# A change to a kernel

A Trainium2 kernel in Tile for eight cores. Each change is traced through the code before it is run; then its result is given, and at the end why.

## The inputs

From the reference program:

~~~python
D_MODEL = 1024
BATCH = 1
SEQ = 256
DEPTH = 2
DEC_BATCH = 1
DEC_SEQ = 512
PAST_LEN = 128
F32 = jnp.float32
NORM_EPS = 1e-6
HEAD_DIM = 64
ROT_DIM = HEAD_DIM // 4
ROPE_THETA = 500000.0
A_PATTERNS = ((128, 1), (512, 4), (2048, 16))
A_GROUPS = len(A_PATTERNS)
A_HEADS = 6
A_WIDTH = A_HEADS * HEAD_DIM
A_QKV = A_GROUPS * A_WIDTH
B_HEADS = 4
B_HEAD_DIM = 128
B_WIDTH = B_HEADS * B_HEAD_DIM
B_CONV = 3
B_CHUNK = 64
C_HEADS = 4
C_QK_DIM = HEAD_DIM
C_V_DIM = 2 * C_QK_DIM
C_QK_WIDTH = C_HEADS * 2 * C_QK_DIM
C_WIDTH = C_HEADS * C_V_DIM
C_QBLK = 128
N_BRANCH = 3
BRANCH_WIDTH = A_WIDTH + B_WIDTH + C_WIDTH
D_FF = -(-8 * D_MODEL // (3 * 256)) * 256
IN_SPLITS = (A_QKV, A_QKV, A_QKV, B_WIDTH, B_WIDTH, B_WIDTH, 4 * B_HEADS,
             C_QK_WIDTH, C_QK_WIDTH, C_WIDTH, N_BRANCH * D_MODEL)
IN_COLS = sum(IN_SPLITS)
IN_OFFSETS = tuple(int(v) for v in np.cumsum(IN_SPLITS)[:-1])
kernel_name = "hybrid_dilated_mlstm_diffattn_encoder"
def setup_float32(seed: int = 0) -> dict:
    key = jax.random.key(0)
    ks = jax.random.split(key, 24)
    def nrm(k, shape, scale):
        return jax.random.normal(k, shape, F32) * scale
    def gain(k, shape):
        return 1.0 + 0.05 * jax.random.normal(k, shape, F32)
    forget_mask = jnp.array([0.0, 1.0, 0.0, 1.0], F32)[None, :, None]
    forget_init = jnp.linspace(3.0, 6.0, B_HEADS, dtype=F32)[None, None, :]
    return {
        "x_prompt": nrm(ks[0], (BATCH, SEQ, D_MODEL), 1.0),
        "x_sample": nrm(ks[1], (DEC_BATCH, DEC_SEQ, D_MODEL), 1.0),
        "norm1_g": gain(ks[2], (DEPTH, D_MODEL)),
        "w_in": nrm(ks[3], (DEPTH, D_MODEL, IN_COLS), D_MODEL ** -0.5),
        "a_qn_g": gain(ks[4], (DEPTH, HEAD_DIM)),
        "a_kn_g": gain(ks[5], (DEPTH, HEAD_DIM)),
        "b_conv_w": nrm(ks[6], (DEPTH, B_CONV, B_WIDTH), B_CONV ** -0.5),
        "b_conv_b": nrm(ks[7], (DEPTH, B_WIDTH), 0.02),
        "b_wq": nrm(ks[8], (DEPTH, B_HEADS, B_HEAD_DIM, B_HEAD_DIM), B_HEAD_DIM ** -0.5),
        "b_wk": nrm(ks[9], (DEPTH, B_HEADS, B_HEAD_DIM, B_HEAD_DIM), B_HEAD_DIM ** -0.5),
        "b_gate_bias": nrm(ks[10], (DEPTH, 4, B_HEADS), 0.1) + forget_mask * forget_init,
        "b_hn_g": gain(ks[11], (DEPTH, B_WIDTH)),
        "c_qn_g": gain(ks[12], (DEPTH, C_QK_DIM)),
        "c_kn_g": gain(ks[13], (DEPTH, C_QK_DIM)),
        "c_lambda": nrm(ks[14], (DEPTH, 4, C_QK_DIM), 0.1),
        "c_hn_g": gain(ks[15], (DEPTH, C_V_DIM)),
        "w_branch": nrm(ks[16], (DEPTH, BRANCH_WIDTH, D_MODEL), B_WIDTH ** -0.5),
        "w_out": nrm(ks[17], (DEPTH, D_MODEL, D_MODEL), D_MODEL ** -0.5),
        "norm2_g": gain(ks[18], (DEPTH, D_MODEL)),
        "w_ffn_in": nrm(ks[19], (DEPTH, D_MODEL, 2 * D_FF), D_MODEL ** -0.5),
        "w_ffn_out": nrm(ks[20], (DEPTH, D_FF, D_MODEL), D_FF ** -0.5),
    }
def setup_float32(seed=0):
    import zlib
    import numpy as np
    out = dict(_drawn_inputs(seed))
    spreads = {}
    factors = {'a_qn_g': 8.0, 'a_kn_g': 8.0}
    for name, (base, spread) in spreads.items():
        noise = np.random.default_rng([zlib.crc32(name.encode()), seed]).standard_normal(out[name].shape)
        drawn = base * np.exp(spread * noise) if base else spread * noise
        out[name] = jnp.asarray(drawn.astype(out[name].dtype))
    for name, factor in factors.items():
        out[name] = (out[name] * factor).astype(out[name].dtype)
    return out
def setup_inputs():
    return {k: jnp.asarray(v).astype(jnp.bfloat16) for k, v in setup_float32(0).items()}
~~~

## The kernel

This version passes the check below. Parts that the changes do not touch are left out, as marked.

~~~python
import math
import ml_dtypes
import numpy as np
import concourse.bass as bass
from concourse import mybir
BF = mybir.dt.bfloat16
HF = mybir.dt.float16
F32 = mybir.dt.float32
AF = mybir.ActivationFunctionType
ALU = mybir.AluOpType
AX = mybir.AxisListType
EPS = 1e-6
NEG = -1e30
DEPTH = 2
SEC_T1, SEC_T2, SEC_T3, SEC_CQ, SEC_CK, SEC_BC, SEC_BO, SEC_VN, SEC_VC = 0, 128, 256, 384, 512, 640, 768, 896, 1232
NW = 1360
CLAMP = 1e18
def input_shard_spec():
    return {}
def _consts():
    c = {}
    i = np.arange(128)
# ... lines 23 to 50 left out
    C = np.ones((64, 768))
    S = np.zeros((64, 768))
# ... lines 53 to 56 left out
    C = np.concatenate([C, C], 0)
    S = np.concatenate([S, S], 0)
# ... lines 59 to 72 left out
    ch = np.concatenate([c[n] for n in half], 1).astype(np.float16)
# ... lines 74 to 91 left out
def kernel(tc, ins, outs):
# ... lines 93 to 103 left out
    with ExitStack() as es:
# ... lines 105 to 107 left out
        sp = es.enter_context(tc.sbuf_pool(name="sp", bufs=1))
        wk = es.enter_context(tc.sbuf_pool(name="wk", bufs=2))
        bw = es.enter_context(tc.sbuf_pool(name="bw", bufs=7))
        f2 = es.enter_context(tc.sbuf_pool(name="f2", bufs=6))
        f3 = es.enter_context(tc.sbuf_pool(name="f3", bufs=3))
# ... lines 113 to 118 left out
        def PR():
            return pr.tile([128, 512], F32, name="prt")
        def PN():
            return pn.tile([128, 512], F32, name="pnt")
        def PA():
            return pa.tile([128, 512], F32, name="pat")
        def PV():
            return pv_.tile([128, 512], F32, name="pvt")
        CH = ((0, 512), (512, 768))
        cb = sp.tile([128, cb_np.shape[1]], BF, name="cb")
        ch = sp.tile([128, ch_np.shape[1]], HF, name="ch")
        cf = sp.tile([128, 512], F32, name="cf")
        ct = sp.tile([128, 2560], BF, name="ct")
        def K(n):
            o, w = coff[n]
            return (ch if n in ("I", "BLK", "ROT", "CT", "ST") else cb)[:, o : o + w]
        identf, trif, trib, onef = cf[:, 0:128], cf[:, 128:256], cf[:, 256:384], cf[:, 384:512]
        xT = sp.tile([128, 2, 8, 48], F32, name="xT")
        XG = sp.tile([128, 8, 768], HF, name="XG")
        XN = sp.tile([128, 8, 768], HF, name="XN")
# ... lines 139 to 144 left out
        rows = sp.tile([32, 128], BF, name="rows")
        rows2 = sp.tile([22, 128], BF, name="rows2")
# ... lines 147 to 159 left out
        grow = sp.tile([128, 2, 16], BF, name="grow")
        lamr = sp.tile([128, 2, 256], BF, name="lamr")
# ... lines 162 to 166 left out
        prm = sp.tile([128, 56], F32, name="prm")
        ps = PA()
        psb = ps.bitcast(BF)
        ibf = sp.tile([54, 54], BF, name="ibf")
        nc.vector.tensor_copy(ibf[:], K("I")[0:54, 0:54])
        nc.tensor.transpose(psb[:, 0:32], rows[0:32, :], ibf[0:32, 0:32])
        nc.vector.tensor_copy(prm[:, 0:32], psb[:, 0:32])
        def n1g(l):
            return prm[:, l * 8 : l * 8 + 8]
        def n2g(l):
            return prm[:, 16 + l * 8 : 24 + l * 8]
        def gcol(l, i):
            return prm[:, 32 + 2 * i + l : 33 + 2 * i + l]
        def bcf(l, i):
            o = (42 + 3 * l + i) if i < 3 else {3: 48, 4: 50, 5: 52, 6: 54}[i] + l
            return prm[:, o : o + 1]
        epsc = sp.tile([128, 4], F32, name="epsc")
        nc.vector.memset(epsc[:, 0:1], EPS)
        nc.vector.memset(epsc[:, 1:2], -math.log(8.0))
        nc.vector.memset(epsc[0:64, 2:3], -math.log(8.0))
        nc.vector.memset(epsc[64:128, 2:3], 0.0)
        nc.vector.memset(epsc[:, 3:4], 0.0)
        eps = epsc[:, 0:1]
        lam = sp.tile([128, 2], F32, name="lam")
        chg = sp.tile([128, 2], F32, name="chg")
        nc.scalar.preload_act_table_set("natural_log_exp_and_others")
        wi = wp.tile([128, 8, NW], BF, name="wi")
        wbq = wp.tile([128, 2, 128], BF, name="wbq")
        rg = es.enter_context(tc.sbuf_pool(name="rg", bufs=7))
        def chunk():
            return rg.tile([128, 4096], BF, name="ring")
        def load_in(l):
            W = ins["w_in"][l].rearrange("(k p) c -> p k c", p=128)
            def ld(dst, off, n, base):
                nc.sync.dma_start(out=wi[:, :, dst : dst + n], in_=W[:, :, bass.ds(base + off, n)])
            def small():
                nc.sync.dma_start(out=wbq[:, 0, :], in_=ins["b_wq"][l, bass.ds(hh, 1), :, :].rearrange("a d e -> (a d) e"))
                nc.sync.dma_start(out=wbq[:, 1, :], in_=ins["b_wk"][l, bass.ds(hh, 1), :, :].rearrange("a d e -> (a d) e"))
# ... lines 205 to 226 left out
        def load_gate(l, hold=None):
            W = ins["w_in"][l].rearrange("(k p) c -> p k c", p=128)
            for j in range(6):
                t = chunk()
                v = t[:].rearrange("p (k c) -> p k c", k=8)
                d = nc.sync.dma_start(out=v, in_=W[:, :, 6544 + j * 512 : 6544 + j * 512 + 512])
                if hold is not None:
                    tc.add_manual_dep(d.ins, hold, mybir.DependencyInfo(mybir.DependencyClass.Sync, mybir.DependencyReason.DATA), reason="hold")
                wts["g", j] = v
        def load_branch(l):
            Wb = ins["w_branch"][l]
            V = Wb[0:384, :].rearrange("(k p) c -> p k c", p=128)
# ... lines 239 to 243 left out
            V = Wb[384:1408, :].rearrange("(k p) c -> p k c", p=128)
# ... lines 245 to 250 left out
        def load_out(l):
            V = ins["w_out"][l].rearrange("(k p) c -> p k c", p=128)
            for j in range(2):
                t = chunk()
                v = t[:].rearrange("p (k c) -> p k c", c=1024)
                nc.sync.dma_start(out=v, in_=V[:, 4 * j : 4 * j + 4, :])
                for h in range(4):
                    wts["o", j * 4 + h] = v[:, h, :]
        def load_ffn(l):
            V = ins["w_ffn_in"][l].rearrange("(k p) c -> p k c", p=128)
# ... lines 261 to 265 left out
            U = ins["w_ffn_out"][l]
# ... lines 267 to 271 left out
        GROUP = [list(range(8))]
        def bcast(out_ap, in_ap, **kw):
            with tc.collective(replica_groups=GROUP, shared_outs=[out_ap], sems=1) as cc:
                (recv,) = cc.sems
                inc = cc.remote_dma_broadcast_einops(out_ap, in_ap, remote_sem=recv, **kw)
                cc.wait_inc(recv, inc, acquire=[out_ap])
        xnT = sp.tile([128, 2, 8, 48], HF, name="xnT")
        xTk = xT[:].rearrange("p h k c -> p k h c")
        XNf = XN[:].rearrange("p k f -> p (k f)")
        pTb = sp.tile([128, 8, 192], BF, name="pTb")
        SO = sp.tile([128, 8, 192], HF, name="SO")
        nc.gpsimd.memset(SO[:], 0.0)
        V0 = sp.tile([128, 6, 128], HF, name="V0")
        V12 = sp.tile([128, 6, 2, 128], HF, name="V12")
        VBC = sp.tile([128, 6, 2, 130], HF, name="VBC")
# ... lines 287 to 289 left out
        cpad = sp.tile([128, 772], HF, name="cpad")
        nc.gpsimd.memset(cpad[:], 0.0)
        nMa = sp.tile([128, 768], BF, name="nMa")
        nMb = sp.tile([128, 768], BF, name="nMb")
        nc.gpsimd.memset(nMa[:], 0.0)
        nc.gpsimd.memset(nMb[:], 0.0)
        q0z = sp.tile([128, 768], HF, name="q0z")
        q1z = sp.tile([128, 768], HF, name="q1z")
        q2z = sp.tile([128, 768], HF, name="q2z")
        k2z = sp.tile([128, 768], HF, name="k2z")
        qCz = sp.tile([128, 2, 384], HF, name="qCz")
# ... lines 301 to 305 left out
        cumz = sp.tile([128, 2, 6], F32, name="cumz")
        nc.gpsimd.memset(cumz[:], 0.0)
        xb = f3.tile([128, 768], F32, name="f3k").bitcast(BF)[0:96, 0:1024]
        def rms_T(gt, h):
            xg = f3.tile([128, 768], F32, name="f3k")[:, 0:384].rearrange("p (k t) -> p k t", k=8)
            ps = PA()
            sq = bw.tile([128, 512], HF, name="bfw").bitcast(BF)[:, 0:384].rearrange("p (k t) -> p k t", k=8)
            nc.scalar.activation(sq, xT[:, h, :, :], AF.Square)
            nc.gpsimd.tensor_tensor(xg, xT[:, h, :, :], gt.unsqueeze(2).to_broadcast([128, 8, 48]), op=ALU.mult)
            for k in range(8):
                lo = nc.tensor.matmul(ps[:, 0:48], K("ONE"), sq[:, k, :], start=(k == 0), stop=(k == 7))
            r = f2.tile([128, 512], F32, name="f2k")[:, 0:48]
            nc.scalar.activation(r, ps[:, 0:48], AF.Ln, scale=1.0 / 1024, bias=eps)
            nc.scalar.activation(r, r, AF.Exp, scale=-0.5)
            for k0 in range(0, 8, 4) if h == 0 else (0,):
                k1 = k0 + 4 if h == 0 else 8
                nc.vector.tensor_tensor(xnT[:, h, k0:k1, :], xg[:, k0:k1, :], r.unsqueeze(1).to_broadcast([128, k1 - k0, 48]), op=ALU.mult)
            return lo
        def keep_warm(n, after, PP=None, src=None):
            if n == 0:
                return after
            with tc.issue_after(after.ins):
                ps = (PP or PV)()
                for _ in range(n):
                    mm_ = nc.tensor.matmul(ps[:, 0 : 512 if src is None else 384], K("IB") if src is None else K("I"), cb[:, 0:512] if src is None else src[:, 0:384], start=True, stop=True)
            return mm_
        def xgh(h):
            return XGf[:, h * 3072 : h * 3072 + 3072].rearrange("p (r f) -> p r f", r=8)
        def ag(h):
            bcast(xgh(h), xnT[:, h, :, :].rearrange("p k t -> p (k t)"), repeat="R p f -> S p R f")
        def sigmoid_from(dst, src, shape, neg_bias=None):
            e = f2.tile([128, 512], F32, name="f2k")
            ev = e[0 : shape[0], 0 : shape[1]]
            if neg_bias is None:
                nc.scalar.activation(ev, src, AF.Exp, scale=-1.0)
            else:
                nc.scalar.activation(ev, src, AF.Exp, scale=-1.0, bias=neg_bias)
            nc.vector.tensor_scalar(ev, ev, CLAMP, None, op0=ALU.min)
            nc.scalar.activation(ev, ev, AF.Ln, bias=1.0)
            return nc.scalar.activation(dst, ev, AF.Exp, scale=-1.0)
        def local_norm():
            g = n1g(0)
            st = wk.tile([128, 6], F32, name="stl")
            xns = {}
            order = (0, 1, 4, 5, 2, 3)
            for it, t in enumerate(order):
                junk = f2.tile([128, 512], F32, name="f2k").bitcast(BF)[:, :]
# ... lines 353 to 356 left out
                if t in (1, 3, 5):
                    ss = st[:, t - 1 : t + 1]
                    nc.scalar.activation(ss, ss, AF.Ln, scale=1.0 / 1024, bias=eps)
                    nc.scalar.activation(ss, ss, AF.Exp, scale=-0.5)
                    for u_ in (t - 1, t):
                        xn = f2.tile([128, 512], F32, name="f2k").bitcast(HF)[:, :]
                        nc.vector.tensor_scalar(xn, xa[:, u_, :], st[:, u_ : u_ + 1], None, op0=ALU.mult)
                        xns[u_] = xn
                    if t == 3:
                        lastp = keep_warm(6, lastp, PA, ch)
                    for k4 in range(2):
                        ps = PR() if k4 == 0 else PN()
                        psb = ps.bitcast(HF)
                        for kk in range(4):
                            for j in range(2):
                                k = k4 * 4 + kk
                                lastp = nc.tensor.transpose(psb[:, kk * 256 + j * 128 : kk * 256 + j * 128 + 128], xns[t - 1 + j][:, k * 128 : k * 128 + 128], K("I"))
                        dst = XN[:, k4 * 4 : k4 * 4 + 4, (t - 1) * 128 : (t + 1) * 128]
                        if k4 == 1:
# ... lines 376 to 380 left out
        def own_xn():
            for t in range(2):
                nc.scalar.activation(xnT[:, t, :, 0:16], XN[:, :, bass.ds(pid * 16 + (512 + t * 128), 16)], AF.Copy)
                nc.scalar.activation(xnT[:, t, :, 16:48], XN[:, :, bass.ds(pid * 32 + t * 256, 32)], AF.Copy)
        for l in range(DEPTH):
            sig = w1.tile([128, 24, 96], HF, name="sig")
            def gates(js, PP):
                for j in js:
                    ps = PP()
                    for mm in range(4):
                        for k in range(8):
                            nc.tensor.matmul(ps[:, mm * 96 : mm * 96 + 96], wts["g", j][:, k, mm * 128 : mm * 128 + 128], xnT[:, :, k, :], start=(k == 0), stop=(k == 7))
                    sigmoid_from(sig[:, j * 4 : j * 4 + 4, :].rearrange("p k t -> p (k t)"), ps[:, 0:384], (128, 384))
# ... lines 394 to 413 left out
            def proj(sec, h):
                ps = PR()
                for k in range(8):
                    nc.tensor.matmul(ps[:, 0:256], wi[:, k, sec : sec + 128], XN[:, k, h * 256 : h * 256 + 256], start=(k == 0), stop=(k == 7))
                for k in range(8):
                    nc.tensor.matmul(ps[:, 256:384], wi[:, k, sec : sec + 128], XN[:, k, 512 + h * 128 : 640 + h * 128], start=(k == 0), stop=(k == 7))
                return ps
            def pieces(h):
                return ((0, 256, h * 256), (256, 384, 512 + h * 128))
            def proj_half(sec):
                ps = PR()
                for k in range(8):
                    nc.tensor.matmul(ps[:, 0:256], wi[:, k, sec : sec + 128], XN[:, k, bass.ds(th * 256, 256)], start=(k == 0), stop=(k == 7))
                for k in range(8):
                    mmi = nc.tensor.matmul(ps[:, 256:384], wi[:, k, sec : sec + 128], XN[:, k, bass.ds(512 + th * 128, 128)], start=(k == 0), stop=(k == 7))
                return [(ps, 0, 384, mmi)]
            def qk_norm(ps, gi, ebias, C, S, pcs, dsts):
                n = 384
                sq = bw.tile([128, 512], HF, name="bfw").bitcast(BF)
                raw = bw.tile([128, 512], HF, name="bfw")
# ... lines 434 to 440 left out
                r = f2.tile([128, 512], F32, name="f2k")
                nc.scalar.activation(r[:, 0:n], sps[:, 0:n], AF.Ln, bias=eps)
                nc.scalar.activation(r[:, 0:n], r[:, 0:n], AF.Exp, scale=-0.5, bias=ebias)
                ta = bw.tile([128, 512], HF, name="bfw")
                tb = bw.tile([128, 512], HF, name="bfw")
# ... lines 446 to 453 left out
            CT_, ST_ = K("CT"), K("ST")
            k01 = w1.tile([128, 768], HF, name="k01")
            kC = w1.tile([128, 768], HF, name="kC")
            def qk(sec, gi, ebias, h, dsts):
                qk_norm(proj(sec, h), gi, ebias, CT_[:, h * 384 : h * 384 + 384], ST_[:, h * 384 : h * 384 + 384], pieces(h), dsts)
            def t1(h):
                qk(SEC_T1, 0, epsc[:, 1:2], h, [(q0z[0:64, :], 0, 64), (q1z[64:128, :], 64, 128)])
            def t2(h):
                qk(SEC_T2, 1, epsc[:, 3:4], h, [(k01[:], 0, 128)])
            def t3(h):
                qk(SEC_T3, 2, epsc[:, 2:3], h, [(q2z[64:128, :], 0, 64), (k2z[64:128, :], 64, 128)])
            def ck(h):
                qk(SEC_CK, 4, epsc[:, 3:4], h, [(kC[:], 0, 128)])
            def bc(h):
                ps = proj(SEC_BC, h)
                nc.vector.tensor_copy(cpad[:, 1 + h * 256 : 257 + h * 256], ps[:, 0:256])
                nc.vector.tensor_copy(cpad[:, 515 + h * 128 : 643 + h * 128], ps[:, 256:384])
            G = w1.tile([128, 6, 16], F32, name="G")
            def vnat(ts):
                for t in ts:
                    ps = PV()
                    for k in range(8):
                        lt = XN[:, k, t * 128 : t * 128 + 128]
                        nc.tensor.matmul(ps[:, 0:336], lt, wi[:, k, SEC_VN : SEC_VN + 336], start=(k == 0), stop=(k == 7))
                    nc.scalar.activation(V0[:, t, 0:64], ps[:, 0:64], AF.Copy)
                    nc.vector.tensor_copy(VBC[:, t, :, 0:128], ps[:, 64:320].rearrange("p (a b) -> p a b", a=2))
                    nc.vector.tensor_tensor(G[:, t, :], ps[:, 320:336], grow[:, l, :], op=ALU.add)
# ... lines 481 to 489 left out
            dg = w1.tile([128, 3, 128], HF, name="dg")
            for j in range(3):
                nc.vector.tensor_scalar(dg[:, j, :], K("I"), bcf(l, j), None, op0=ALU.mult)
            u = w1.tile([128, 768], HF, name="u")
            kB = w1.tile([128, 768], HF, name="kB")
            qB = w1.tile([128, 384], HF, name="qB")
            for a, b in CH:
# ... lines 497 to 501 left out
                su = bw.tile([128, 512], HF, name="bfw")
# ... lines 503 to 512 left out
            gh = w1.tile([128, 6, 4], F32, name="gh")
            nc.vector.tensor_copy(gh[:].unsqueeze(3), G[:].rearrange("p t (j h) -> p t j h", j=4)[:, :, :, bass.ds(hh, 1)])
            fv = gh[:, :, 1:4:2]
            nab = w1.tile([128, 6, 2], F32, name="nab")
# ... lines 517 to 519 left out
            lf = w1.tile([128, 2, 6], F32, name="lf")
# ... lines 521 to 531 left out
            bb = w1.tile([128, 2, 6], F32, name="bb")
            nc.vector.tensor_copy(bb[:], bps[:, 0:12].rearrange("p (d t) -> p d t", d=2))
            aa = w1.tile([128, 2, 6], F32, name="aa")
            nc.vector.tensor_tensor(aa[:], gh[:, :, 0:4:2].rearrange("p t d -> p d t"), bb[:], op=ALU.subtract)
            Ms = []
            for d in range(2):
                M = f3.tile([128, 768], F32, name="f3k")
# ... lines 539 to 547 left out
            mo = w1.tile([128, 3, 2], F32, name="mo")
            for d in range(2):
                for j in range(3):
                    mj = Ms[d][:, bass.ds(th * 256 + j * 128, 128)] if j < 2 else Ms[d][:, bass.ds(th * 128 + 512, 128)]
                    junk = wk.tile([128, 128], F32, name="tmp")
                    nc.vector.scalar_tensor_tensor(junk[:], mj, 1.0, identf, op0=ALU.mult, op1=ALU.mult, accum_out=mo[:, j, d : d + 1])
            emh = w1.tile([128, 3, 2], F32, name="emh")
# ... lines 555 to 564 left out
            CQ_, SQ_ = CT_[:, bass.ds(th * 384, 384)], ST_[:, bass.ds(th * 384, 384)]
            qk_norm(ps, 3, epsc[:, 1:2], CQ_, SQ_, ((0, 384, 0),), [(qCz[0:64, 0, :], 0, 64), (qCz[64:128, 1, :], 64, 128)])
            D = XGf[:, 0:2560].rearrange("p (d f) -> p d f", d=2)
            for d in range(2):
                Xm = t5.tile([128, 1280], F32, name="t5k")
# ... lines 570 to 594 left out
            so = bw.tile([128, 512], HF, name="bfw")[:, 0:384]
            sga = sigmoid_from(so, ps[:, 0:384], (128, 384))
            sog = w1.tile([128, 384], HF, name="sog")
# ... lines 598 to 603 left out
            if l == 0:
                with tc.issue_after(sgi.ins), tc.issue_after(boi.ins), tc.issue_after(sga.ins):
                    for l_ in range(DEPTH):
                            li = 0.8 - 0.6 * math.exp(-0.3 * l_)
                            lpr = wk.tile([128, 2, 64], F32, name="lampr")
                            lv = lamr[:, l_, :].rearrange("p (a b c) -> p a b c", a=2, b=2)
                            nc.vector.tensor_tensor(lpr[:], lv[:, :, 0, :], lv[:, :, 1, :], op=ALU.mult)
                            ss = wk.tile([128, 2], F32, name="lamss")
                            nc.vector.reduce_sum(ss[:], lpr[:], axis=AX.X)
                            nc.scalar.activation(ss[:], ss[:], AF.Exp)
                            nc.vector.tensor_tensor(lam[:, l_ : l_ + 1], ss[:, 0:1], ss[:, 1:2], op=ALU.subtract)
                            nc.vector.tensor_scalar(lam[:, l_ : l_ + 1], lam[:, l_ : l_ + 1], li, None, op0=ALU.add)
                            nc.vector.tensor_scalar(chg[:, l_ : l_ + 1], bcf(l_, 5), 1.0 - li, None, op0=ALU.mult)
                    ps = PV()
                    psb = ps.bitcast(BF)
                    for k in range(8):
                        nc.tensor.transpose(psb[:, k * 96 : k * 96 + 96], xb[:, k * 128 : k * 128 + 128], K("IB")[0:96, 0:96])
                    nc.vector.tensor_copy(xTk, psb[:, 0:768].rearrange("p (k h c) -> p k h c", k=8, h=2))
            if l == 0:
                gates(range(0, 3), PR)
            def cls(tile_, t):
                if t < 4:
                    return tile_[:, t:512:4]
                return tile_[:, 512 + (t - 4) : 768 : 2]
            def nat(tile_, t):
                return tile_[:, t * 128 : t * 128 + 128]
            def window(t):
                lo, hi = (0, 512) if t < 4 else (512, 768)
                a, b = max(lo, t * 128 - 64), min(hi, t * 128 + 192)
                w0 = a - (t * 128 - 64)
                return a, b, w0
            mx = w1.tile([128, 12], BF, name="mx")
# ... lines 636 to 639 left out
                nc.tensor.matmul(ps[:, 0 : b - a], K("IB"), K("MN")[:, w0 : w0 + b - a], start=False, stop=True)
                nc.vector.reduce_max(mx[:, t : t + 1], ps[:, 0 : b - a], axis=AX.X)
                ps = PA()
                nc.tensor.matmul(ps[:, 0:256], K("IB"), K("MS") if t < 4 else K("MP"), start=True, stop=False)
# ... lines 644 to 646 left out
            ncl = bw.tile([128, 512], HF, name="bfw").bitcast(BF)[0:1, :]
# ... lines 648 to 654 left out
                    nc.tensor.transpose(psb[0:1, 512 + o : 512 + o + 128], mx[:, 6 + t : 7 + t], K("IB"))
                    nc.tensor.transpose(psb[0:1, o : o + 128], mx[:, t : t + 1], K("IB"))
# ... lines 657 to 664 left out
            mc = w1.tile([128, 6], BF, name="mc")
# ... lines 666 to 678 left out
                    nc.tensor.transpose(psb[0:1, o : o + 128], mc[:, m * 3 + t : m * 3 + t + 1], K("IB"))
            nc.scalar.activation(nMc[0:1, :], psb[0:1, 0:768], AF.Copy)
            gates(range(3, 6), PV)
            P = D
# ... lines 683 to 690 left out
            hn = w1.tile([128, 3, 128], F32, name="hn")
            hss = w1.tile([128, 3], F32, name="hss")
            dB = wk.tile([128, 3, 2], F32, name="dB")
# ... lines 694 to 707 left out
            for kind, t in work:
# ... lines 709 to 711 left out
                PT = wk.tile([128, 256], HF, name="PT")
# ... lines 713 to 716 left out
                    nc.tensor.matmul(ps[:, 0:n], K("IB"), K("MN")[:, w0 : w0 + n], start=False, stop=False)
# ... lines 718 to 723 left out
                    nc.tensor.matmul(ps[:, 0:256], K("IB"), K("MS") if t < 4 else K("MP"), start=True, stop=False)
# ... lines 725 to 733 left out
            rd = f3.tile([128, 768], F32, name="f3k")[0:64, :]
# ... lines 735 to 749 left out
            for t in range(3):
                pv = pvB[t]
                tmp = wk.tile([128, 128], F32, name="tmp")
# ... lines 753 to 757 left out
            hb = bw.tile([128, 512], HF, name="bfw")[:, 0:384].rearrange("p (t c) -> p t c", t=3)
# ... lines 759 to 765 left out
            PC = XGf[:, 2560:5120].rearrange("p (d f) -> p d f", d=2)
# ... lines 767 to 775 left out
            oc = w1.tile([128, 3, 128], F32, name="oc")
            oss = w1.tile([128, 3], F32, name="oss")
            dC = wk.tile([128, 3, 2], F32, name="dC")
            pvCb = [PN(), PN()]
            pvC = [(b_[:, 0:130], b_[:, 130:260]) for b_ in pvCb] + [(pvCb[0][:, 260:390], pvCb[1][:, 260:390])]
            for t in range(3):
                for d in range(2):
                    sb = range(4) if t < 2 else range(4, 6)
                    for s in sb:
                        a = s * 256 + t * 128 if s < 4 else 1024 + (s - 4) * 128
                        lastc = nc.tensor.matmul(pvC[t][d][:, 0:129], PC[:, d, a : a + 128], VBC[:, s, 1, 0:129], start=(s == sb[0]), stop=(s == sb[-1]))
            for j in range(2):
                nc.vector.reciprocal(dC[:, j, :].unsqueeze(2), pvCb[j][:, 0:260].rearrange("p (d c) -> p d c", d=2)[:, :, 128:129])
                nc.vector.reciprocal(dC[:, 2, j : j + 1], pvCb[j][:, 388:389])
            RO = XN[:, 0:2, :].rearrange("p a (r c) -> p (a r) c", c=192)
            with tc.collective(replica_groups=GROUP, shared_outs=[RO[:, :, 0:144]], sems=1) as cc:
                ia = cc.remote_dma_broadcast_einops(RO[:, :, 0:144], SO[:, :, 0:144], remote_sem=cc.sems[0], rearrange="R p S f -> S p R f")
                cc.wait_inc(cc.sems[0], ia, acquire=[RO[:, :, 0:144]])
            RA = w1.tile([128, 3, 96], HF, name="RA")
            nc.gpsimd.tensor_copy(RA[0:64, :, :], RO[0:64, 0:6:2, 0:96])
            nc.gpsimd.tensor_copy(RA[64:128, :, :], RO[0:64, 1:6:2, 0:96])
            wm = keep_warm(2, lastc)
            with tc.issue_after(wm.ins):
                mT = w1.tile([128, 8, 96], HF, name="mT")
                mixps = {}
                for br in (1, 0):
                    for half in range(2):
                        ps = PR() if br == 1 else PV()
                        for mm in range(4):
                            cs = slice((half * 4 + mm) * 128, (half * 4 + mm) * 128 + 128)
                            if br == 0:
                                ops = [(wts["a", a], RA[:, a, :]) for a in range(3)]
                            else:
                                ops = [(wts["b", (br - 1) * 4 + h], RO[:, 2 * h : 2 * h + 2, 48 + 48 * br : 96 + 48 * br]) for h in range(4)]
                            for j, (w, rh) in enumerate(ops):
                                mmx = nc.tensor.matmul(ps[:, mm * 96 : mm * 96 + 96], w[:, cs], rh, start=(j == 0), stop=(j == len(ops) - 1))
                        mixps[br, half] = ps
            with tc.issue_after(mmx.ins):
                nc.vector.tensor_scalar(dC[:, :, 1], dC[:, :, 1], lam[:, l : l + 1], None, op0=ALU.mult)
                for t in range(3):
                    pvc = pvC[t]
                    tmp = wk.tile([128, 128], F32, name="tmp")
                    nc.scalar.activation(tmp[:], pvc[1][:, 0:128], AF.Copy, scale=dC[:, t, 1:2])
                    nc.vector.scalar_tensor_tensor(oc[:, t, :], pvc[0][:, 0:128], dC[:, t, 0:1], tmp[:], op0=ALU.mult, op1=ALU.subtract)
                    nc.scalar.activation(tmp[:], oc[:, t, :], AF.Square, accum_out=oss[:, t : t + 1])
                nc.scalar.activation(oss[:], oss[:], AF.Ln, scale=1.0 / 128, bias=eps)
                nc.scalar.activation(oss[:], oss[:], AF.Exp, scale=-0.5)
                ob = bw.tile([128, 512], HF, name="bfw")[:, 0:384].rearrange("p (t c) -> p t c", t=3)
                ps = PA()
                psb = ps.bitcast(HF)
                for t in range(3):
                    nc.vector.tensor_scalar(ob[:, t, :], oc[:, t, :], oss[:, t : t + 1], None, op0=ALU.mult)
                    lastt = nc.tensor.transpose(psb[:, t * 128 : t * 128 + 128], ob[:, t, :], K("I"))
                nc.vector.tensor_scalar(SO[:, :, 160:192], psb[:, 0:256].rearrange("p (r c) -> p r c", r=8), chg[:, l : l + 1], None, op0=ALU.mult)
                lastso = nc.vector.tensor_scalar(SO[:, :, 144:160], psb[:, 256:384].rearrange("p (r c) -> p r c", r=8), chg[:, l : l + 1], None, op0=ALU.mult)
            with tc.collective(replica_groups=GROUP, shared_outs=[RO[:, :, 144:192]], sems=1) as cc:
                ic = cc.remote_dma_broadcast_einops(RO[:, :, 144:192], SO[:, :, 144:192], remote_sem=cc.sems[0], rearrange="R p S f -> S p R f")
                cc.wait_inc(cc.sems[0], ic, acquire=[RO[:, :, 144:192]])
            with tc.issue_after(lastso.ins):
                for br in (1, 0):
# ... lines 836 to 881 left out
            def xk(h, k0, k1):
                return xgh(h)[:, :, k0 * 48 : k1 * 48]
            PCS = ((0, 0, 4), (0, 4, 8), (1, 0, 8))
            with tc.collective(replica_groups=GROUP, shared_outs=[xk(*p_) for p_ in PCS], sems=3) as cc:
                incs = [
                    cc.remote_dma_broadcast_einops(xk(*p_), xnT[:, p_[0], p_[1] : p_[2], :].rearrange("p k t -> p (k t)"), remote_sem=cc.sems[i_], repeat="R p f -> S p R f")
                    for i_, p_ in enumerate(PCS)
                ]
                for i_, p_ in enumerate(PCS):
                    cc.wait_inc(cc.sems[i_], incs[i_], acquire=[xk(*p_)])
            hT = t5.tile([128, 3, 768], BF, name="t5k")
            hold = None
            last_layer = l == DEPTH - 1
            for h in range(2):
                for m in range(3):
                    n = 128 if m < 2 else 96
                    pgu = []
                    for gu in range(2):
                        ps = ((PR, PA), (PN, PV))[m % 2][gu]()
                        for k in range(8):
                            if hold is None:
                                with tc.issue_after(wm.ins):
                                    mm = nc.tensor.matmul(ps[0:n, 0:384], wts["f", gu][:, k, m * 128 : m * 128 + n], xgh(h)[:, :, k * 48 : k * 48 + 48], start=True, stop=False)
                                hold = mm.ins.name
                                continue
                            mm = nc.tensor.matmul(ps[0:n, 0:384], wts["f", gu][:, k, m * 128 : m * 128 + n], xgh(h)[:, :, k * 48 : k * 48 + 48], start=(k == 0), stop=(k == 7))
                        pgu.append(ps[0:n, 0:384])
                    e = f2.tile([128, 512], F32, name="f2k")
                    ev = e[0:n, 0:384]
                    nc.scalar.activation(ev, pgu[0], AF.Exp, scale=-1.0)
                    nc.vector.tensor_scalar(ev, ev, CLAMP, None, op0=ALU.min)
                    nc.scalar.activation(ev, ev, AF.Ln, bias=1.0)
                    nc.scalar.activation(ev, ev, AF.Exp, scale=-1.0)
                    nc.vector.tensor_tensor(ev, pgu[0], ev, op=ALU.mult)
                    nc.vector.tensor_tensor(hT[0:n, m, h * 384 : h * 384 + 384], pgu[1], ev, op=ALU.mult)
                if h == 0 and not last_layer:
                    load_gate(l + 1, hold)
                pT = (SO.bitcast(BF)[:], pTb[:])
                rT = [XGf.bitcast(BF)[:, (2 * h + q) * 1536 : (2 * h + q) * 1536 + 1536].rearrange("p (s f) -> p s f", s=8) for q in range(2)]
                if last_layer:
                    xoT = bw.tile([128, 512], HF, name="bfw").bitcast(BF)[:, 0:384].rearrange("p (k t) -> p k t", k=8)
                with tc.collective(replica_groups=GROUP, shared_outs=rT, sems=2) as cc:
                    incs = []
                    for q in range(2):
                        for cq_ in range(4):
                            ct_ = q * 4 + cq_
                            ps = (PR, PA, PN, PV)[ct_ % 4]()
                            for m in range(3):
                                n = 128 if m < 2 else 96
                                nc.tensor.matmul(ps[:, 0:384], wts["f2"][0:n, m, ct_ * 128 : ct_ * 128 + 128], hT[0:n, m, h * 384 : h * 384 + 384], start=(m == 0), stop=(m == 2))
# ... lines 932 to 935 left out
                            else:
                                nc.scalar.activation(dst, src, AF.Copy)
                        incs.append(cc.remote_dma_broadcast_einops(rT[q], pT[q], remote_sem=cc.sems[q], rearrange="R p S f -> S p R f"))
                    for q in range(2):
                        cc.wait_inc(cc.sems[q], incs[q], acquire=[rT[q]])
                        if h == 0:
                            ps = f2.tile([128, 512], F32, name="f2k")
                            nc.vector.reduce_sum(ps[:, 0:192], rT[q].rearrange("p s f -> p f s"), axis=AX.X)
                        else:
                            ps = PR()
                            for r in range(8):
                                nc.tensor.matmul(ps[:, 0:192], K("IB"), rT[q][:, r, :], start=(r == 0), stop=(r == 7))
                        psv = ps[:, 0:192].rearrange("p (k t) -> p k t", k=4)
                        xv = xT[:, h, q * 4 : q * 4 + 4, :]
                        nc.vector.tensor_tensor(xoT[:, q * 4 : q * 4 + 4, :] if last_layer else xv, psv, xv, op=ALU.add)
                if not last_layer:
                    rms_T(n1g(l + 1), h)
                    ag(h)
                else:
                    fins = [chunk()[0:48, :].rearrange("p (r c) -> p r c", c=512) for _ in range(2)]
                    with tc.collective(replica_groups=GROUP, shared_outs=fins, sems=2) as cc:
                        incs = []
                        for q in range(2):
                            ps = PA()
                            psb = ps.bitcast(BF)
                            for kk in range(4):
                                nc.tensor.transpose(psb[0:48, kk * 128 : kk * 128 + 128], xoT[:, q * 4 + kk, :], K("IB"))
                            xo = f2.tile([128, 512], F32, name="f2k").bitcast(BF)[0:48, 0:512]
                            if q == 0:
                                nc.vector.tensor_copy(xo, psb[0:48, 0:512])
                            else:
                                nc.scalar.activation(xo, psb[0:48, 0:512], AF.Copy)
                            incs.append(cc.remote_dma_broadcast_einops(fins[q], xo, remote_sem=cc.sems[q], repeat="R p f -> S p R f"))
                        for q in range(2):
                            cc.wait_inc(cc.sems[q], incs[q], acquire=[fins[q]])
                    for q in range(2):
                        cs = slice(q * 512, q * 512 + 512)
                        nc.sync.dma_start(out=outs[0][0, h * 128 : h * 128 + 128, cs].rearrange("(r j) c -> j r c", r=8), in_=fins[q][0:16, :, :])
                        nc.scalar.dma_start(out=outs[1][0, h * 256 : h * 256 + 256, cs].rearrange("(r j) c -> j r c", r=8), in_=fins[q][16:48, :, :])
~~~

## The check

Each version is built for the chip and then run in the instruction-level simulator with its race detector on. The run must end, and the outputs must be finite and agree with the reference within bounds. A version can fail by a data race, a semaphore race, a deadlock, NaN or inf, wrong values, a read of memory that it has not written, or a refusal by the build. The simulator fills memory that was never written with NaN and refuses most reads of bytes that still belong to an earlier tile. Tile gives a tile its slot at its first write; tiles of one tag take their slots in the order in which the code first writes them, while other ready work may be reordered; a deadlock over slots is found when the kernel is built. The race detector takes semaphore waits and drains, with what follows from them, as order. Queue order serves between TensorE's matmuls and transposes, except in the row-tile case below; on another engine it does not order a compute instruction's write after an earlier compute instruction's read, whatever the distance. It also counts as data races, when nothing orders them, two engines on one PSUM bank and 32-partition quadrant, reads included; two matmuls from different row tiles of one tiling mode into one bank and quadrant; and two Pool instructions in which different Q7 cores both read or both write the same 16 partitions, the cores being counted from each operand's start partition. A wait on an engine's compute instruction covers its earlier compute instructions. Most reads of SBUF or PSUM bytes last written under another tensor's name are refused, padding included.

## Change 1, to the kernel above

~~~diff
--- before.py
+++ after.py
@@ -188,6 +188,7 @@
         nc.vector.memset(epsc[:, 3:4], 0.0)
         eps = epsc[:, 0:1]
         lam = sp.tile([128, 2], F32, name="lam")
+        lamn = sp.tile([128, 2], F32, name="lamn")
         chg = sp.tile([128, 2], F32, name="chg")
         nc.scalar.preload_act_table_set("natural_log_exp_and_others")
         wi = wp.tile([128, 8, NW], BF, name="wi")
@@ -363,7 +364,7 @@
                         nc.vector.tensor_scalar(xn, xa[:, u_, :], st[:, u_ : u_ + 1], None, op0=ALU.mult)
                         xns[u_] = xn
                     if t == 3:
-                        lastp = keep_warm(6, lastp, PA, ch)
+                        lastp = keep_warm(8, lastp, PA, ch)
                     for k4 in range(2):
                         ps = PR() if k4 == 0 else PN()
                         psb = ps.bitcast(HF)
@@ -613,6 +614,7 @@
                             nc.scalar.activation(ss[:], ss[:], AF.Exp)
                             nc.vector.tensor_tensor(lam[:, l_ : l_ + 1], ss[:, 0:1], ss[:, 1:2], op=ALU.subtract)
                             nc.vector.tensor_scalar(lam[:, l_ : l_ + 1], lam[:, l_ : l_ + 1], li, None, op0=ALU.add)
+                            nc.vector.tensor_scalar(lamn[:, l_ : l_ + 1], lam[:, l_ : l_ + 1], -1.0, None, op0=ALU.mult)
                             nc.vector.tensor_scalar(chg[:, l_ : l_ + 1], bcf(l_, 5), 1.0 - li, None, op0=ALU.mult)
                     ps = PV()
                     psb = ps.bitcast(BF)
@@ -777,16 +779,19 @@
             oss = w1.tile([128, 3], F32, name="oss")
             dC = wk.tile([128, 3, 2], F32, name="dC")
             pvCb = [PN(), PN()]
-            pvC = [(b_[:, 0:130], b_[:, 130:260]) for b_ in pvCb] + [(pvCb[0][:, 260:390], pvCb[1][:, 260:390])]
-            for t in range(3):
-                for d in range(2):
+            pvC = [tuple(b_[:, t * 130 : t * 130 + 130] for b_ in pvCb) for t in range(3)]
+            for d in range(2):
+                for t in range(3):
                     sb = range(4) if t < 2 else range(4, 6)
                     for s in sb:
                         a = s * 256 + t * 128 if s < 4 else 1024 + (s - 4) * 128
                         lastc = nc.tensor.matmul(pvC[t][d][:, 0:129], PC[:, d, a : a + 128], VBC[:, s, 1, 0:129], start=(s == sb[0]), stop=(s == sb[-1]))
-            for j in range(2):
-                nc.vector.reciprocal(dC[:, j, :].unsqueeze(2), pvCb[j][:, 0:260].rearrange("p (d c) -> p d c", d=2)[:, :, 128:129])
-                nc.vector.reciprocal(dC[:, 2, j : j + 1], pvCb[j][:, 388:389])
+            nd = [b_[:, 0:390].rearrange("p (t c) -> p t c", t=3)[:, :, 128] for b_ in pvCb]
+            n0s = f2.tile([128, 512], F32, name="f2k")
+            nc.scalar.activation(n0s[:, 0:390], pvCb[0][:, 0:390], AF.Copy)
+            n0v = n0s[:, 0:390].rearrange("p (t c) -> p t c", t=3)
+            nc.vector.reciprocal(dC[:, :, 1], nd[1])
+            nc.vector.scalar_tensor_tensor(dC[:, :, 1], n0v[:, :, 128], lamn[:, l : l + 1], dC[:, :, 1], op0=ALU.mult, op1=ALU.mult)
             RO = XN[:, 0:2, :].rearrange("p a (r c) -> p (a r) c", c=192)
             with tc.collective(replica_groups=GROUP, shared_outs=[RO[:, :, 0:144]], sems=1) as cc:
                 ia = cc.remote_dma_broadcast_einops(RO[:, :, 0:144], SO[:, :, 0:144], remote_sem=cc.sems[0], rearrange="R p S f -> S p R f")
@@ -811,14 +816,14 @@
                                 mmx = nc.tensor.matmul(ps[:, mm * 96 : mm * 96 + 96], w[:, cs], rh, start=(j == 0), stop=(j == len(ops) - 1))
                         mixps[br, half] = ps
             with tc.issue_after(mmx.ins):
-                nc.vector.tensor_scalar(dC[:, :, 1], dC[:, :, 1], lam[:, l : l + 1], None, op0=ALU.mult)
+                sqs = f2.tile([128, 512], F32, name="f2k")
                 for t in range(3):
                     pvc = pvC[t]
-                    tmp = wk.tile([128, 128], F32, name="tmp")
-                    nc.scalar.activation(tmp[:], pvc[1][:, 0:128], AF.Copy, scale=dC[:, t, 1:2])
-                    nc.vector.scalar_tensor_tensor(oc[:, t, :], pvc[0][:, 0:128], dC[:, t, 0:1], tmp[:], op0=ALU.mult, op1=ALU.subtract)
-                    nc.scalar.activation(tmp[:], oc[:, t, :], AF.Square, accum_out=oss[:, t : t + 1])
-                nc.scalar.activation(oss[:], oss[:], AF.Ln, scale=1.0 / 128, bias=eps)
+                    nc.vector.scalar_tensor_tensor(oc[:, t, :], pvc[1][:, 0:128], dC[:, t, 1:2], n0v[:, t, 0:128], op0=ALU.mult, op1=ALU.add)
+                    nc.scalar.activation(sqs[:, t * 128 : t * 128 + 128], oc[:, t, :], AF.Square, accum_out=oss[:, t : t + 1])
+                nc.vector.scalar_tensor_tensor(dC[:, :, 0], n0v[:, :, 128], 128.0 * EPS, n0v[:, :, 128], op0=ALU.mult, op1=ALU.mult)
+                nc.vector.tensor_tensor(oss[:], oss[:], dC[:, :, 0], op=ALU.add)
+                nc.scalar.activation(oss[:], oss[:], AF.Ln, scale=1.0 / 128)
                 nc.scalar.activation(oss[:], oss[:], AF.Exp, scale=-0.5)
                 ob = bw.tile([128, 512], HF, name="bfw")[:, 0:384].rearrange("p (t c) -> p t c", t=3)
                 ps = PA()
@@ -892,6 +897,51 @@
             hT = t5.tile([128, 3, 768], BF, name="t5k")
             hold = None
             last_layer = l == DEPTH - 1
+            rTs = {}
+            def finish(h, rT):
+                if last_layer:
+                    xoT = bw.tile([128, 512], HF, name="bfw").bitcast(BF)[:, 0:384].rearrange("p (k t) -> p k t", k=8)
+                for q in range(2):
+                    if h == 0 and q == 0:
+                        ps = f2.tile([128, 512], F32, name="f2k")
+                        nc.vector.reduce_sum(ps[:, 0:192], rT[q].rearrange("p s f -> p f s"), axis=AX.X)
+                    elif h == 0:
+                        ps = f3.tile([128, 768], F32, name="f3k")
+                        rv = rT[q].rearrange("p s f -> p (s f)")
+                        nc.gpsimd.tensor_tensor(ps[:], rv[:, 0:768], rv[:, 768:1536], op=ALU.add)
+                        nc.gpsimd.tensor_tensor(ps[:, 0:384], ps[:, 0:384], ps[:, 384:768], op=ALU.add)
+                        nc.gpsimd.tensor_tensor(ps[:, 0:192], ps[:, 0:192], ps[:, 192:384], op=ALU.add)
+                    else:
+                        ps = PR()
+                        for r in range(8):
+                            nc.tensor.matmul(ps[:, 0:192], K("IB"), rT[q][:, r, :], start=(r == 0), stop=(r == 7))
+                    psv = ps[:, 0:192].rearrange("p (k t) -> p k t", k=4)
+                    xv = xT[:, h, q * 4 : q * 4 + 4, :]
+                    nc.vector.tensor_tensor(xoT[:, q * 4 : q * 4 + 4, :] if last_layer else xv, psv, xv, op=ALU.add)
+                if not last_layer:
+                    rms_T(n1g(l + 1), h)
+                    ag(h)
+                else:
+                    fins = [chunk()[0:48, :].rearrange("p (r c) -> p r c", c=512) for _ in range(2)]
+                    with tc.collective(replica_groups=GROUP, shared_outs=fins, sems=2) as cc:
+                        incs = []
+                        for q in range(2):
+                            ps = PA()
+                            psb = ps.bitcast(BF)
+                            for kk in range(4):
+                                nc.tensor.transpose(psb[0:48, kk * 128 : kk * 128 + 128], xoT[:, q * 4 + kk, :], K("IB"))
+                            xo = f2.tile([128, 512], F32, name="f2k").bitcast(BF)[0:48, 0:512]
+                            if q == 0:
+                                nc.vector.tensor_copy(xo, psb[0:48, 0:512])
+                            else:
+                                nc.scalar.activation(xo, psb[0:48, 0:512], AF.Copy)
+                            incs.append(cc.remote_dma_broadcast_einops(fins[q], xo, remote_sem=cc.sems[q], repeat="R p f -> S p R f"))
+                        for q in range(2):
+                            cc.wait_inc(cc.sems[q], incs[q], acquire=[fins[q]])
+                    for q in range(2):
+                        cs = slice(q * 512, q * 512 + 512)
+                        nc.sync.dma_start(out=outs[0][0, h * 128 : h * 128 + 128, cs].rearrange("(r j) c -> j r c", r=8), in_=fins[q][0:16, :, :])
+                        nc.scalar.dma_start(out=outs[1][0, h * 256 : h * 256 + 256, cs].rearrange("(r j) c -> j r c", r=8), in_=fins[q][16:48, :, :])
             for h in range(2):
                 for m in range(3):
                     n = 128 if m < 2 else 96
@@ -916,10 +966,12 @@
                     nc.vector.tensor_tensor(hT[0:n, m, h * 384 : h * 384 + 384], pgu[1], ev, op=ALU.mult)
                 if h == 0 and not last_layer:
                     load_gate(l + 1, hold)
+                if h == 1:
+                    with tc.issue_after(mm.ins):
+                        finish(0, rTs[0])
                 pT = (SO.bitcast(BF)[:], pTb[:])
                 rT = [XGf.bitcast(BF)[:, (2 * h + q) * 1536 : (2 * h + q) * 1536 + 1536].rearrange("p (s f) -> p s f", s=8) for q in range(2)]
-                if last_layer:
-                    xoT = bw.tile([128, 512], HF, name="bfw").bitcast(BF)[:, 0:384].rearrange("p (k t) -> p k t", k=8)
+                rTs[h] = rT
                 with tc.collective(replica_groups=GROUP, shared_outs=rT, sems=2) as cc:
                     incs = []
                     for q in range(2):
@@ -938,37 +990,4 @@
                         incs.append(cc.remote_dma_broadcast_einops(rT[q], pT[q], remote_sem=cc.sems[q], rearrange="R p S f -> S p R f"))
                     for q in range(2):
                         cc.wait_inc(cc.sems[q], incs[q], acquire=[rT[q]])
-                        if h == 0:
-                            ps = f2.tile([128, 512], F32, name="f2k")
-                            nc.vector.reduce_sum(ps[:, 0:192], rT[q].rearrange("p s f -> p f s"), axis=AX.X)
-                        else:
-                            ps = PR()
-                            for r in range(8):
-                                nc.tensor.matmul(ps[:, 0:192], K("IB"), rT[q][:, r, :], start=(r == 0), stop=(r == 7))
-                        psv = ps[:, 0:192].rearrange("p (k t) -> p k t", k=4)
-                        xv = xT[:, h, q * 4 : q * 4 + 4, :]
-                        nc.vector.tensor_tensor(xoT[:, q * 4 : q * 4 + 4, :] if last_layer else xv, psv, xv, op=ALU.add)
-                if not last_layer:
-                    rms_T(n1g(l + 1), h)
-                    ag(h)
-                else:
-                    fins = [chunk()[0:48, :].rearrange("p (r c) -> p r c", c=512) for _ in range(2)]
-                    with tc.collective(replica_groups=GROUP, shared_outs=fins, sems=2) as cc:
-                        incs = []
-                        for q in range(2):
-                            ps = PA()
-                            psb = ps.bitcast(BF)
-                            for kk in range(4):
-                                nc.tensor.transpose(psb[0:48, kk * 128 : kk * 128 + 128], xoT[:, q * 4 + kk, :], K("IB"))
-                            xo = f2.tile([128, 512], F32, name="f2k").bitcast(BF)[0:48, 0:512]
-                            if q == 0:
-                                nc.vector.tensor_copy(xo, psb[0:48, 0:512])
-                            else:
-                                nc.scalar.activation(xo, psb[0:48, 0:512], AF.Copy)
-                            incs.append(cc.remote_dma_broadcast_einops(fins[q], xo, remote_sem=cc.sems[q], repeat="R p f -> S p R f"))
-                        for q in range(2):
-                            cc.wait_inc(cc.sems[q], incs[q], acquire=[fins[q]])
-                    for q in range(2):
-                        cs = slice(q * 512, q * 512 + 512)
-                        nc.sync.dma_start(out=outs[0][0, h * 128 : h * 128 + 128, cs].rearrange("(r j) c -> j r c", r=8), in_=fins[q][0:16, :, :])
-                        nc.scalar.dma_start(out=outs[1][0, h * 256 : h * 256 + 256, cs].rearrange("(r j) c -> j r c", r=8), in_=fins[q][16:48, :, :])
+            finish(1, rTs[1])
~~~

### Trace

1. Hunks in the diff's order.
   - `lamn`: a new `[128, 2]` F32 tile in `sp` (8 bytes per partition).
   - `keep_warm(6, ...)` becomes `keep_warm(8, ...)`: two more matmuls into one PA bank.
   - `lamn[:, l_]` is written from `lam` in the `l == 0` block.
   - `pvC` is laid out anew: bank `pvCb[d]` now holds t = 0, 1, 2 at columns 0, 130, 260, and the loops run d then t. The reciprocals are replaced by an f2k tile `n0s` filled from `pvCb[0][:, 0:390]`, one reciprocal and one `scalar_tensor_tensor`.
   - The head-norm block uses `sqs` (f2k), `n0v`, and a scaled epsilon in `dC[:, :, 0]`.
   - `finish(h, rT)` takes over the residual tail. For h = 0, q = 1 it sums on Pool in an f3k tile.
   - `finish(0, rTs[0])` is called after the gate/up matmuls of h = 1; `finish(1, rTs[1])` after the loop. `rTs` carries the views.

2. `lamn`: is it written before it is read? The line `nc.vector.tensor_scalar(lamn[:, l_ : l_ + 1], lam[:, l_ : l_ + 1], -1.0, ...)` runs for l_ = 0 and 1 when l = 0, earlier in the code than the AV section. The read `lamn[:, l : l + 1]` covers one of those columns. Tile tracks the dependency, so both layers read written data.

3. `keep_warm(8, lastp, PA, ch)`: each trip writes `ps[:, 0:384]` with start and stop both True and reads `src[:, 0:384]` of `ch`. Eight TensorE writes into one bank from one full tile are in queue order, so two more change nothing.

4. New PSUM layout: does one group's start destroy another's sum? Trips for d = 0: t = 0 runs s = 0..3 into columns 0..128, t = 1 runs s = 0..3 into 130..258, t = 2 runs s = 4, 5 into 260..388. Each group ends before the next begins. The Trainium skill's PSUM page says that the first matmul of a group clears the written bits of the bank, not its data, so finished sums survive. The d = 1 trips repeat this in `pvCb[1]`. The operands `PC[:, d, a : a + 128]` have a = 0, 128, 1024 at the first s of each t, as before, and the last a is 1024 + 128 = 1152. The sums are right.

5. Which columns does the matmul leave unwritten? The output is `pvC[t][d][:, 0:129]` of a 130-column slice. Written columns are 0..128, 130..258, 260..388. Columns 129, 259 and 389 of each bank are written by no instruction of these tiles.

6. Who reads them? In the old code the reciprocals took `[:, :, 128:129]` and `388:389`, and the rest of the block read `[:, 0:128]`; the gap columns were never touched. The new code has `nc.scalar.activation(n0s[:, 0:390], pvCb[0][:, 0:390], AF.Copy)`. It reads columns 0..389 without a gap, so 129, 259 and 389 are in it on all 128 partitions.

7. What lies in those columns? `pvCb` comes from `PN()`, tag `pnt`. Earlier `pnt` tiles used the same slots: in `local_norm` the `PN()` tile takes transposes `psb[:, kk * 256 + j * 128 ...]` with kk up to 3 and j up to 1, reaching HF column 1023, which is the whole 2 KiB bank. In a slot with that history the gap columns still hold an earlier tile's bytes; in an untouched slot they were never written. No memset of `pvCb` is printed between `pvCb = [PN(), PN()]` and the copy, and the diff's context shows these lines contiguous. Either state is a read that the check does not allow. No schedule avoids it, since the copy always covers the columns and nobody writes them.

8. Would the values have mattered? `n0v` is used at `[:, :, 128]` and `[:, t, 0:128]`, so columns 129, 259, 389 of `n0s` are never used downstream. NaN would therefore not travel to an output; the fault is the read itself.

9. The algebra: `dC[:, :, 1]` becomes n0·(−lam)/n1, and `oc` becomes pv1·dC1 + pv0, which is n0 times the old `oc`. The sum of squares then scales by n0², and the added 128·EPS·n0² scales the epsilon alike, so the normalised result is unchanged. `nd[0]` is unused. Only one PSUM input occurs in each VectorE instruction (`pvc[1]`; `n0v` is SBUF), which is legal.

10. The f2k slots: `n0s` lives from the copy to its last read in the norm block, `sqs` within that block. The tag has six buffers, and no other f2k tile is printed between them. No slot cycle shows.

11. `finish`: is Pool legal there? `rv` is an XGf view in SBUF, the f3k tile is SBUF, and every operand starts at partition 0, so each Q7 core keeps to its own partitions. Sums fold 1536 → 768 → 384 → 192, which adds the eight 192-wide shards. Three f3k buffers serve it and the `xg` of `rms_T`.

12. `ag(0)` moved later: it writes `xgh(0)` = XGf columns 0..3071, which `rTs[0]` also occupies (2 × 1536). The reduces of `finish(0)` precede it in the code and feed `rms_T`, so a data chain orders them locally. `rTs[1]` uses columns 3072..6143, disjoint. The waits on `rT[q]` stay inside the h = 0 collective, before `finish(0)`.

13. For the last layer, `fins` of h = 0 are `chunk()` tiles first written in code order, followed by those of h = 1; seven ring buffers hold them. `last_layer` is set before the call. No cycle appears in the printed lines.

14. Weighing: the only fault found is the 390-column copy over three columns per bank that no matmul of the tile fills. It is met in layer 0, before the new `finish` runs, and on every schedule. The forecast is a refused read of unwritten or foreign PSUM bytes.

Verdict before the run: it reads memory that it has not written, or goes out of bounds (chance of passing: 5 in 100).

### Result

The version read memory that it had not written, or went out of bounds.

~~~text
concourse.bass_interp.WorkerFailure: Worker process crashed during simulation: 1 (exit code 1), 2 (exit code 1), 3 (exit code 1), 4 (exit code 1), 5 (exit code 1), 6 (exit code 1), 7 (exit code 1), 8 (exit code 1)
Worker 1 raised RuntimeError: Attempt to read data for psum tensor pnt_1627 (id: 112) accessed memory that's potentially conflicting with
- pnt_1612 (line 122, id: 110)
(The other workers' errors are in this exception's `raised`, and on stderr.)
~~~

## Trying a fix

Steps 5 to 7 found it. The message's reader is `pnt_1627`, likely `pvCb[0]`; `pnt_1612` is the earlier tile whose bytes remain in columns 129, 259 and 389. The 390-column copy into `n0s` must skip them and copy 129 columns per t.

~~~diff
--- before.py
+++ after.py
@@ -789,6 +789,6 @@
             nd = [b_[:, 0:390].rearrange("p (t c) -> p t c", t=3)[:, :, 128] for b_ in pvCb]
             n0s = f2.tile([128, 512], F32, name="f2k")
-            nc.scalar.activation(n0s[:, 0:390], pvCb[0][:, 0:390], AF.Copy)
             n0v = n0s[:, 0:390].rearrange("p (t c) -> p t c", t=3)
+            nc.scalar.activation(n0v[:, :, 0:129], pvCb[0][:, 0:390].rearrange("p (t c) -> p t c", t=3)[:, :, 0:129], AF.Copy)
             nc.vector.reciprocal(dC[:, :, 1], nd[1])
             nc.vector.scalar_tensor_tensor(dC[:, :, 1], n0v[:, :, 128], lamn[:, l : l + 1], dC[:, :, 1], op0=ALU.mult, op1=ALU.mult)
~~~

The patched copy reads columns 0 to 128 of each 130-column slice, exactly what the matmuls write, and every later read through `n0v` stays within the same 129 columns. The reciprocal takes only column 128 of each slice. No tile or byte is added. The remaining risk is a second fault hidden behind the first: the moved `finish(0)` with its collectives and Pool sums was never reached. The printed lines show no cycle or overlap there, so a pass is likely. Chance of passing: 81 in 100.

The patched version passed the check.

The run confirms that the narrowed copy ends the refused read and that the moved `finish` calls pass with it; the patched version was not run on a chip. The patch cures the fault, adds no wait and gives up no part of the change. In the cause, "must skip them" is too strong: a 129-column pitch in `pvC`, `nd` and `n0v` would leave no gap, so the copy could stay one unbroken run, of 387 columns. The patch alters only this copy, so the pass bears out that the refused reader was `pvCb[0]`.

## Why change 1 failed

The rule comes from the check: most reads of bytes last written under another tensor's name are refused, padding included. Before the change, the reciprocals took only each group's column 128 or column 388, and the other reads took `[:, 0:128]`, so the padding between groups stayed unread.

Only the checker objects. `n0s` is used at `n0v[:, :, 128]` and `n0v[:, t, 0:128]`, so a chip would copy three stale columns that nothing reads.

The trace in hindsight. Steps 5 to 7 decided it. The message settles step 7's either-or: the bytes belonged to an earlier tile, rather than being never written. Step 8 rightly separates the read from any numerical harm.

Step 10 holds: no line is left out between the copy and the norm block, and no other f2k tile stands there. The pass of the patched version, which keeps `finish` unchanged, agrees with steps 12 and 13 on `ag(0)` and the ring.

To carry over. When a change replaces narrow reads of a PSUM tile by one wide copy, list the columns that are written in that tile at the new pitch, by the matmuls or by anything else, and check that the copy reads no others.
